# A change to a kernel

A Trainium2 kernel in Tile for eight cores. Each change is traced through the code before it is run; then its result is given, and at the end why.

## The inputs

From the reference program:

~~~python
D_MODEL = 1024
BATCH = 1
SEQ = 256
DEPTH = 2
HEAD_DIM = 64
D_MIX = D_MODEL
GROUP_W = D_MIX // 4
N_HEADS_A = GROUP_W // HEAD_DIM
N_HEADS_B = GROUP_W // HEAD_DIM
N_GROUPS_C = 4
N_GROUPS_D = 4
MOBA_BLOCK = 256
MOBA_TOPK = 3
QBLOCK = 128
ROPE_THETA = 500000.0
ROPE_DIM = HEAD_DIM // 4
SGU_CHUNK = 128
POOL_WINDOWS = (2, 4, 8, 16)
D_FF = 2816
CONV_WIDTH = 3
DN_ALPHA = (2 * DEPTH) ** 0.25
DN_BETA = (8 * DEPTH) ** -0.25
LN_EPS = 1e-5
IN_SIZES = (GROUP_W, GROUP_W, GROUP_W, GROUP_W, GROUP_W, GROUP_W, N_HEADS_B, GROUP_W, GROUP_W, GROUP_W)
IN_SPLITS = tuple(int(s) for s in np.cumsum(IN_SIZES)[:-1])
N_IN = int(sum(IN_SIZES))
kernel_name = "hybrid_moba_fox_sgu_pool_block"
_drawn_inputs = setup_float32
def setup_float32(seed: int = 0) -> dict:
    key = jax.random.key(0)
    ks = jax.random.split(key, 20)
    L = DEPTH
    nrm = jax.random.normal
    f32 = jnp.float32
    ch = GROUP_W // N_GROUPS_D
    return {
        'x': nrm(ks[0], (BATCH, SEQ, D_MODEL), f32),
        'w_in': nrm(ks[1], (L, D_MODEL, N_IN), f32) * D_MODEL ** -0.5,
        'b_forget': 3.0 + 0.1 * nrm(ks[2], (L, N_HEADS_B), f32),
        'sgu_ln_g': 1.0 + 0.05 * nrm(ks[3], (L, GROUP_W), f32),
        'sgu_ln_b': 0.02 * nrm(ks[4], (L, GROUP_W), f32),
        'sgu_w': nrm(ks[5], (L, N_GROUPS_C, SGU_CHUNK, SGU_CHUNK), f32) * SGU_CHUNK ** -0.5,
        'sgu_b': 1.0 + 0.1 * nrm(ks[6], (L, N_GROUPS_C, SGU_CHUNK), f32),
        'pool_w': nrm(ks[7], (L, N_GROUPS_D, ch, ch), f32) * ch ** -0.5,
        'pool_scale': 1.0 + 0.1 * nrm(ks[8], (L, GROUP_W), f32),
        'w_o': nrm(ks[9], (L, D_MIX, D_MODEL), f32) * D_MIX ** -0.5 * DN_BETA,
        'ln1_g': 1.0 + 0.05 * nrm(ks[10], (L, D_MODEL), f32),
        'ln1_b': 0.02 * nrm(ks[11], (L, D_MODEL), f32),
        'w_up': nrm(ks[12], (L, D_MODEL, 2 * D_FF), f32) * D_MODEL ** -0.5,
        'conv_w': nrm(ks[13], (L, CONV_WIDTH, 2 * D_FF), f32) * CONV_WIDTH ** -0.5,
        'conv_b': 0.02 * nrm(ks[14], (L, 2 * D_FF), f32),
        'w_down': nrm(ks[15], (L, D_FF, D_MODEL), f32) * D_FF ** -0.5 * DN_BETA,
        'ln2_g': 1.0 + 0.05 * nrm(ks[16], (L, D_MODEL), f32),
        'ln2_b': 0.02 * nrm(ks[17], (L, D_MODEL), f32),
    }
def setup_float32(seed=0):
    import zlib
    import numpy as np
    out = dict(_drawn_inputs(seed))
    spreads = {}
    factors = {'b_forget': 64.0,
     'sgu_ln_g': 8.0,
     'sgu_ln_b': 33.377,
     'sgu_b': 3.328,
     'pool_scale': 2.709,
     'conv_b': 6.606}
    for name, (base, spread) in spreads.items():
        noise = np.random.default_rng([zlib.crc32(name.encode()), seed]).standard_normal(out[name].shape)
        drawn = base * np.exp(spread * noise) if base else spread * noise
        out[name] = __import__('jax').numpy.asarray(drawn.astype(out[name].dtype))
    for name, factor in factors.items():
        out[name] = (out[name] * factor).astype(out[name].dtype)
    return out
def setup_inputs():
    return {k: jnp.asarray(v).astype(jnp.bfloat16) for k, v in setup_float32(0).items()}
~~~

## The kernel

This version passes the check below.

~~~python
import numpy as np
import ml_dtypes
import concourse.bass as bass
from concourse import mybir
BF = mybir.dt.bfloat16
F32 = mybir.dt.float32
ACT = mybir.ActivationFunctionType
ALU = mybir.AluOpType
AX = mybir.AxisListType
CORES = ("core_a", "core_b", "hbm")
GROUPS = [list(range(8))]
ALPHA = float(4 ** 0.25)
EPS = 1e-5
NEG = -1e30
NW = 353
NA = 225
NC = 97
CH = 352
JW = (128, 128, 96)
PE_CONV = {(0, 0), (1, 0), (2, 0), (2, 1)}
def input_shard_spec():
    return {
        "w_o": (None, None, CORES),
        "w_down": (None, None, CORES),
    }
def _constants():
    bf = ml_dtypes.bfloat16
    ident = np.eye(128, dtype=np.float32)
    q, k = np.meshgrid(np.arange(128), np.arange(128), indexing="ij")
    mask = np.where(k > q, NEG, 0.0).astype(np.float32)
    upper = (q <= k).astype(np.float32)
    shared = np.concatenate([ident, mask, -upper, -np.ones_like(upper), upper], axis=1).astype(bf)
    pools, rows = [], []
    pos = np.arange(256, dtype=np.float32)
    inv = np.float32(500000.0) ** (-np.arange(0, 16, 2, dtype=np.float32) / np.float32(16))
    ang = pos[:, None] * inv[None, :]
    cos, sin = np.cos(ang), np.sin(ang)
    for c in range(8):
        win = (2, 4, 8, 16)[c // 2]
        s, t = np.meshgrid(np.arange(256), np.arange(256), indexing="ij")
        band = ((s <= t) & (s > t - win)) / np.minimum(t + 1, win) - (s == t)
        pools.append(np.concatenate([band[:128], band[128:, 128:]], axis=1))
        if c < 4:
            cc = np.concatenate([cos, cos], axis=1)
            ss = np.concatenate([-sin, sin], axis=1)
            flag = 0.0
        else:
            cc = np.ones((256, 16), np.float32)
            ss = np.zeros((256, 16), np.float32)
            flag = 1.0
        cs = np.concatenate([cc, ss], axis=1)
        cs = np.stack([cs * 0.125, cs], axis=1)
        cs = cs.reshape(2, 128, 64).transpose(1, 0, 2).reshape(128, 128)
        ex = np.tile(np.array([[flag, -0.5, 0.125, 1.0]], np.float32), (128, 1))
        rows.append(np.concatenate([cs, ex], axis=1))
    return shared, np.stack(pools).astype(bf), np.stack(rows).astype(np.float32)
def kernel(tc, ins, outs):
    nc = tc.nc
    out = outs[0]
    V, S, T, P = nc.vector, nc.scalar, nc.tensor, nc.gpsimd
    shared_np, pool_np, core_np = _constants()
    shared_d = nc.inline_tensor(shared_np, name="c_shared")
    pool_d = nc.inline_tensor(pool_np, name="c_pool")
    core_d = nc.inline_tensor(core_np, name="c_core")
    with (
        tc.sbuf_pool(name="const", bufs=1) as cp,
        tc.sbuf_pool(name="wts", bufs=1) as wp,
        tc.sbuf_pool(name="xch", bufs=1) as xp,
        tc.sbuf_pool(name="work", bufs=2) as kp,
        tc.psum_pool(name="pbig", bufs=4) as pb,
        tc.psum_pool(name="ptr", bufs=2) as pt,
        tc.psum_pool(name="psm", bufs=1) as psm,
        tc.psum_pool(name="pdm", bufs=1) as pdm,
    ):
        yT = [xp.tile([128, 8, 256], BF, name=f"yT{l}") for l in range(2)]
        z1 = [xp.tile([128, 8, 256], BF, name=f"z1_{l}") for l in range(2)]
        z2 = [xp.tile([128, 8, 256], BF, name=f"z2_{l}") for l in range(2)]
        aT = [[xp.tile([JW[j], 8, 256], BF, name=f"aT{l}_{j}") for j in range(3)] for l in range(2)]
        sr = [xp.tile([128, 8, 6], F32, name=f"sr{n}") for n in range(4)]
        bufs = yT + z1 + z2 + aT[0] + aT[1] + sr
        with tc.manual_schedule(), tc.collective(replica_groups=GROUPS, shared_outs=[b[:] for b in bufs], sems=32) as cc:
            ld = nc.sync.dma_start
            la = nc.scalar.dma_start
            def after(dma, target, why="order"):
                tc.add_manual_dep(
                    dma.ins,
                    target.ins.name,
                    mybir.DependencyInfo(mybir.DependencyClass.Sync, mybir.DependencyReason.DATA),
                    reason=why,
                )
            apid = nc.scalar.partition_id()
            gpid = nc.gpsimd.partition_id()
            x_nat = cp.tile([128, 2, 1024], BF, name="x_nat")
            idt = cp.tile([128, 128], BF, name="idt")
            ld(out=x_nat[:, 0], in_=ins["x"][0, 0:128])
            ld(out=idt[:], in_=shared_d[:, 0:128])
            ld(out=x_nat[:, 1], in_=ins["x"][0, 128:256])
            ident = idt[:]
            pid = nc.sync.partition_id()
            warm_t = cp.tile([128, 256], BF, name="warm_t")
            V.memset(warm_t[:], 0.0)
            vpid = nc.vector.partition_id()
            S.preload_act_table_set("gelu_and_others")
            dm = pdm.tile([128, 256], F32, tag="dm", name="dm")
            def warm(n):
                for _ in range(n):
                    T.matmul(dm[:], lhsT=warm_t[:, 0:128], rhs=warm_t[:], start=True, stop=True)
            c32 = pid * 32
            grp = pid // 2
            qoff = pid * 64 + (pid // 4) * 512
            hb = pid % 4
            W = [wp.tile([128, 8, NW], BF, name=f"w_in{l}") for l in range(2)]
            Wo = [wp.tile([128, 8, 128], BF, name=f"w_o{l}") for l in range(2)]
            Wu = [wp.tile([128, 8, 2 * CH], BF, name=f"w_up{l}") for l in range(2)]
            Wd = [wp.tile([128, 8, 3, 128], BF, name=f"w_dn{l}") for l in range(2)]
            def in_cols(p):
                q = p * 64 + (p // 4) * 512
                return (
                    (0, 64, (p // 2) * 64 + 1796),
                    (64, 32, p * 32 + 1540),
                    (96, 1, p % 4 + 1536),
                    (225, 64, q),
                    (289, 64, q + 256),
                    (97, 64, q + 512),
                    (161, 64, (p // 2) * 64 + 2052),
                )
            def load_in(l, ks, eng, p):
                w = W[l]
                wi = ins["w_in"][l].rearrange("(r p) n -> p r n", p=128)
                cols = in_cols(p)
                return [eng.dma_start(out=w[:, :, cols[k][0] : cols[k][0] + cols[k][1]], in_=wi[:, :, bass.ds(cols[k][2], cols[k][1])]) for k in ks]
            def load_o(l):
                w = Wo[l]
                wo = ins["w_o"][l]
                return [
                    ld(out=w[0:64], in_=wo[0:512].rearrange("(r p) n -> p r n", p=64)),
                    ld(out=w[64:96], in_=wo[512:768].rearrange("(r p) n -> p r n", p=32)),
                    ld(out=w[96:128], in_=wo[768:1024].rearrange("(r p) n -> p r n", p=32)),
                ]
            def load_up(l):
                w = Wu[l]
                wu = ins["w_up"][l].rearrange("(r p) n -> p r n", p=128)
                return [
                    ld(out=w[:, q : q + 4, g * CH : (g + 1) * CH], in_=wu[:, q : q + 4, bass.ds(pid * CH + g * 2816, CH)])
                    for g in range(2)
                    for q in (0, 4)
                ]
            def load_down(l):
                w = Wd[l]
                wd = ins["w_down"][l].rearrange("(r c) n -> c r n", c=CH)
                return [ld(out=w[0:n, :, j], in_=wd[128 * j : 128 * j + n]) for j, n in enumerate(JW)]
            bfh = cp.tile([128, 2, 1], BF, name="bfh")
            bfb = cp.tile([128, 2, 1], F32, name="bfb")
            P.dma_start(out=bfh[:], in_=ins["b_forget"][:, bass.ds(gpid % 4, 1)].partition_broadcast(128))
            load_in(0, (0, 1, 2), nc.scalar, apid)
            load_in(0, (3, 4), nc.sync, pid)
            core = cp.tile([128, 132], F32, name="core")
            ld(out=core[:], in_=core_d[bass.ds(pid, 1)].rearrange("a p n -> p (a n)"))
            cs = core[:, 0:128].rearrange("p (i h n) -> p i h n", i=2, h=2)
            flag = core[:, 128:129]
            mhalf = core[:, 129:130]
            qsc = core[:, 130:132]
            cr = cp.tile([8, 2, CH], BF, name="cr")
            vr = cp.tile([64, 128], BF, name="vr")
            lngb = cp.tile([128, 2, 2, 32], BF, name="lngb")
            sgw = cp.tile([128, 2, 128], BF, name="sgw")
            bsr = cp.tile([1, 2, 128], BF, name="bsr")
            pm = cp.tile([128, 384], BF, name="pm")
            pw = cp.tile([64, 2, 32], BF, name="pw")
            sh = cp.tile([128, 512], BF, name="sh")
            mask = sh[:, 0:128]
            U2 = sh[:, 128:384]
            upper = sh[:, 384:512]
            psh = cp.tile([32, 2], BF, name="psh")
            psc = cp.tile([32, 2], F32, name="psc")
            gB = cp.tile([128, 2, 1024], BF, name="gB")
            gO = cp.tile([128, 128], BF, name="gO")
            for n, k in enumerate(("ln1_g", "ln1_b", "ln2_g", "ln2_b")):
                P.dma_start(out=vr[16 * n : 16 * n + 16], in_=ins[k].rearrange("l (r p) -> (l r) p", p=128))
            agrp = apid // 2
            la(out=bsr[:], in_=ins["sgu_b"][:, bass.ds(agrp, 1)].rearrange("l g t -> g l t"))
            la(
                out=pw[:],
                in_=ins["pool_w"].rearrange("l g c d -> c l g d")[:, :, bass.ds(agrp, 1), bass.ds((apid % 2) * 32, 32)].rearrange("c l g d -> c l (g d)"),
            )
            la(out=psh[:], in_=ins["pool_scale"][:, bass.ds(apid * 32, 32)].rearrange("l c -> c l"))
            for k, o, n in (("conv_w", 0, 6), ("conv_b", 6, 2)):
                src = ins[k].rearrange("l t c -> (l t) c") if n == 6 else ins[k]
                P.dma_start(out=cr[o : o + n], in_=src.rearrange("a (g c) -> a g c", g=2)[:, :, bass.ds(gpid * CH, CH)])
            for n, k in enumerate(("sgu_ln_g", "sgu_ln_b")):
                P.dma_start(out=lngb[:, n], in_=ins[k][:, bass.ds(gpid * 32, 32)].partition_broadcast(128))
            load_in(0, (5, 6), nc.sync, pid)
            ld(out=sh[:], in_=shared_d[:, 128:640])
            ld(out=sgw[:], in_=ins["sgu_w"].rearrange("l g t s -> t l g s")[:, :, bass.ds(grp, 1)].rearrange("t l g s -> t l (g s)"))
            ld(out=pm[:], in_=pool_d[bass.ds(pid, 1)].rearrange("a p n -> p (a n)"))
            load_up(0)
            load_o(0)
            sem_i = [0]
            def gather(dst, src, pat="R p f -> S p R f"):
                s = cc.sems[sem_i[0]]
                sem_i[0] += 1
                inc = cc.remote_dma_broadcast_einops(dst, src, remote_sem=s, repeat=pat)
                cc.wait_inc(s, inc, acquire=[dst])
            ones = cp.tile([128, 32], BF, name="ones")
            P.memset(ones[:], 1.0)
            onesk = cp.tile([128, 2], BF, name="onesk")
            P.memset(onesk[:, 0:1], -1.0 / 1024)
            P.memset(onesk[:, 1:2], 1.0 / 1024)
            warm(11)
            xT = cp.tile([128, 8, 256], BF, name="xT")
            for i in range(2):
                p = pt.tile([128, 8, 128], BF, tag="tr", name="xtp")
                for r in range(8):
                    T.transpose(p[:, r], x_nat[:, i, r * 128 : (r + 1) * 128], ident)
                V.tensor_copy(out=xT[:, :, i * 128 : (i + 1) * 128], in_=p[:])
                warm(1)
            V.tensor_copy(out=bfb[:], in_=bfh[:])
            warm(4)
            xa = [cp.tile([128, 256], BF, name=f"xa{n}") for n in range(4)]
            VT = cp.tile([128, 64], BF, name="VT")
            own = cp.tile([128, 4, 2], F32, name="own")
            owna = cp.tile([128, 4, 2], F32, name="owna")
            CV = cp.tile([128, 3, 16], F32, name="CV")
            wT = cp.tile([128, 2, 128], BF, name="wT")
            sgt = {}
            def prep_sgu():
                sgt["p"] = psm.tile([128, 2, 128], BF, tag="sm", name="wtp")
                for l in range(2):
                    T.transpose(sgt["p"][:, l], sgw[:, l], ident)
            def prep_sgu_v():
                V.tensor_tensor(out=wT[:], in0=sgt["p"][:], in1=upper.unsqueeze(1).to_broadcast([128, 2, 128]), op=ALU.mult)
            def prep_vt():
                sgt["v"] = pt.tile([128, 64], BF, tag="tr", name="vtp")
                T.transpose(sgt["v"][:], vr[:], ident[0:64, 0:64])
            def prep_conv():
                p = sgt["c"] = pb.tile([128, 512], F32, tag="big", name="cvp")[:, 0:24].bitcast(BF).rearrange("p (j n) -> p j n", j=3)
                for j in range(3):
                    for g in range(2):
                        T.transpose(p[0 : JW[j], j, 8 * g : 8 * g + 8], cr[:, g, 128 * j : 128 * j + JW[j]], ident[0:8, 0:8])
            def prep():
                V.tensor_scalar(out=xa[0][:].unsqueeze(1), in0=xT[:, bass.ds(vpid, 1)], scalar1=ALPHA, scalar2=None, op0=ALU.mult)
                V.tensor_copy(out=own[:].unsqueeze(3), in_=VT[:].rearrange("p (n l r) -> p n l r", n=4, l=2)[:, :, :, bass.ds(vpid, 1)])
                V.tensor_scalar(out=owna[:], in0=own[:], scalar1=ALPHA, scalar2=None, op0=ALU.mult)
                V.tensor_copy(out=CV[:, 0:2], in_=sgt["c"][:, 0:2])
                V.tensor_copy(out=CV[0:96, 2], in_=sgt["c"][0:96, 2])
            def conv_p(j, g, l, t):
                return CV[0 : JW[j], j, 8 * g + 3 * l + t : 8 * g + 3 * l + t + 1]
            def conv_bias(j, g, l):
                return CV[0 : JW[j], j, 8 * g + 6 + l : 8 * g + 7 + l]
            dg = {}
            def make_diag(l, split):
                for j, g in sorted(PE_CONV):
                    for t in range(3):
                        d = cp.tile([128, 128], BF, name=f"dg{l}{j}{g}{t}")
                        n = JW[j]
                        if split and j == 2:
                            S.activation(out=d[0:n, 0:n], in_=ident[0:n, 0:n], func=ACT.Copy, scale=conv_p(j, g, l, t))
                        else:
                            last = V.tensor_scalar(out=d[0:n, 0:n], in0=ident[0:n, 0:n], scalar1=conv_p(j, g, l, t), scalar2=None, op0=ALU.mult)
                        dg[l, j, g, t] = d
                return last
            fill = []
            def filler(n):
                for _ in range(n):
                    if fill:
                        fill.pop(0)()
                    else:
                        warm(1)
            def flush():
                while fill:
                    fill.pop(0)()
            def srow_part(o, w, a, n, base, l):
                gb = VT[:, base : base + 32].rearrange("p (t l r) -> p t l r", t=2, l=2)
                hold = {}
                def step(r):
                    def go():
                        if r == 0:
                            hold["p"] = pb.tile([2, n], F32, tag="big", name="srp")
                        T.matmul(hold["p"][:], lhsT=gb[:, :, l, r], rhs=w[:, r, a : a + n], start=(r == 0), stop=(r == 7))
                        if r == 7:
                            S.copy(out=o[:, a : a + n], in_=hold["p"][:])
                    return go
                fill.extend(step(r) for r in range(8))
            zc = [None] * 4
            def post(zps, n, l, dst, mm, ordr=(0, 1), fills=(5, 3)):
                zc[n] = kp.tile([128, 256], BF, name="zc")
                zq = kp.tile([128, 256], BF, name="zq")
                zg = kp.tile([128, 256], BF, name="zg")
                st = kp.tile([128, 2, 3], F32, name="st")
                su = kp.tile([128, 2, 2], F32, name="su")
                gi = 0 if n % 2 == 0 else 2
                hh = [slice(i * 128, (i + 1) * 128) for i in range(2)]
                if n == 3:
                    for i, h in enumerate(hh):
                        mm(i)
                        V.tensor_tensor(out=zg[:, h], in0=zps[i], in1=gO[:], op=ALU.mult)
                        gather(dst[:, :, h], zg[:, h])
                        S.activation(out=zc[n][:, h], in_=zps[i], func=ACT.Copy, accum_out=su[:, i, 0:1])
                        S.activation(out=zq[:, h], in_=zps[i], func=ACT.Square, accum_out=su[:, i, 1:2])
                    V.tensor_scalar(out=st[:, :, 0], in0=su[:, :, 0], scalar1=-1.0 / 1024, scalar2=None, op0=ALU.mult)
                    V.tensor_scalar(out=st[:, :, 1:3], in0=su[:], scalar1=1.0 / 1024, scalar2=None, op0=ALU.mult)
                else:
                    def sq(h):
                        V.tensor_tensor(out=zq[:, h], in0=zc[n][:, h], in1=zc[n][:, h], op=ALU.mult)
                    for k, i in enumerate(ordr):
                        h = hh[i]
                        mm(i)
                        V.tensor_scalar(out=zg[:, h], in0=zps[i], scalar1=own[:, gi, l : l + 1], scalar2=None, op0=ALU.mult)
                        gather(dst[:, :, h], zg[:, h])
                        if k:
                            sq(hh[ordr[0]])
                        V.tensor_copy(out=zc[n][:, h], in_=zps[i])
                    sq(hh[ordr[1]])
                    stp = psm.tile([128, 2, 3], F32, tag="sm", name="stp")
                    filler(fills[0])
                    for k, i in enumerate(ordr):
                        h = hh[i]
                        T.matmul(stp[:, i, 0:2], lhsT=zc[n][:, h], rhs=onesk[:], start=True, stop=True)
                        T.matmul(stp[:, i, 2:3], lhsT=zq[:, h], rhs=onesk[:, 1:2], start=True, stop=True)
                        if k == 0:
                            filler(fills[1])
                    V.tensor_copy(out=st[:], in_=stp[:])
                gather(sr[n][:], st[:].rearrange("p i q -> p (i q)"))
            def stats(n):
                red = kp.tile([128, 2, 3], F32, name="red")
                V.tensor_reduce(out=red[:].rearrange("p i q -> p (i q)"), in_=sr[n][:].rearrange("p r q -> p q r"), axis=AX.X, op=ALU.add)
                var = kp.tile([128, 2], F32, name="var")
                for i in range(2):
                    V.scalar_tensor_tensor(out=var[:, i : i + 1], in0=red[:, i, 0:1], scalar=red[:, i, 1:2], in1=red[:, i, 2:3], op0=ALU.mult, op1=ALU.add)
                V.tensor_scalar(out=var[:], in0=var[:], scalar1=0.0, scalar2=EPS, op0=ALU.max, op1=ALU.add)
                lv = kp.tile([128, 2], F32, name="lv")
                S.activation(out=lv[:], in_=var[:], func=ACT.Ln)
                rs = kp.tile([128, 2], F32, name="rs")
                if n == 3:
                    std = kp.tile([128, 2], F32, name="std")
                    S.activation(out=std[:], in_=lv[:], func=ACT.Exp, scale=0.5)
                    S.activation(out=rs[:], in_=lv[:], func=ACT.Exp, scale=-0.5)
                    return red, rs, std
                S.activation(out=rs[:], in_=lv[:], func=ACT.Exp, scale=-0.5)
                sb = kp.tile([128, 2, 6], BF, name="sb")
                S.activation(out=sb[:, :, 1], in_=lv[:], func=ACT.Exp, scale=0.5)
                V.tensor_copy(out=sb[:, :, 0], in_=red[:, :, 0])
                V.tensor_copy(out=sb[:, :, 2], in_=rs[:])
                V.tensor_tensor(out=sb[:, :, 4], in0=red[:, :, 0], in1=rs[:], op=ALU.mult)
                V.tensor_tensor(out=sb[:, :, 3], in0=rs[:], in1=sb[:, :, 2], op=ALU.subtract)
                return rs, sb
            def rows(sb, on_act):
                p = pt.tile([2, 256], F32, tag="tr", name="rowp")
                for i in range(2):
                    T.matmul(p[:, i * 128 : (i + 1) * 128], lhsT=sb[:, i, 0:2], rhs=ident, start=True, stop=True)
                o = kp.tile([2, 256], BF, name="rows")
                (S.copy if on_act else V.tensor_copy)(out=o[:], in_=p[:])
                return o
            def bcast_r(sb, on_act):
                p = psm.tile([128, 256], F32, tag="sm", name="bcp")
                for i in range(2):
                    h = slice(i * 128, (i + 1) * 128)
                    for q in range(2):
                        T.matmul(p[:, h], lhsT=sb[:, i, 2 + q : 3 + q].to_broadcast([128, 128]), rhs=ident, start=(q == 0), stop=(q == 1))
                rb = kp.tile([128, 256], F32, name="rb")
                (S.copy if on_act else V.tensor_copy)(out=rb[:], in_=p[:])
                return rb
            def bcast_m(sb):
                p = pt.tile([128, 256], F32, tag="tr", name="bcm")
                for i in range(2):
                    T.matmul(p[:, i * 128 : (i + 1) * 128], lhsT=sb[:, i, 4:5].to_broadcast([128, 128]), rhs=ident, start=True, stop=True)
                nb = kp.tile([128, 256], F32, name="nb")
                S.copy(out=nb[:], in_=p[:])
                return nb
            def residual(n, l, rb, nb, e=P):
                t = kp.tile([128, 256], F32, name="xt1")
                e.tensor_tensor(out=t[:], in0=zc[n][:], in1=rb[:], op=ALU.mult)
                t2 = kp.tile([128, 256], F32, name="xt2")
                e.tensor_tensor(out=t2[:], in0=t[:], in1=nb[:], op=ALU.add)
                gi = 0 if n % 2 == 0 else 2
                e.tensor_scalar(out=xa[n + 1][:], in0=t2[:], scalar1=owna[:, gi, l : l + 1], scalar2=owna[:, gi + 1, l : l + 1], op0=ALU.mult, op1=ALU.add)
            sIn = cp.tile([2, NW], BF, name="sIn")
            sU = [cp.tile([2, 2 * CH], BF, name=f"sU{l}") for l in range(2)]
            half = [slice(0, 128), slice(128, 256)]
            def mixer(l, xin):
                w = W[l]
                zb = [pb.tile([128, 512], F32, tag="big", name=f"zb{i}") for i in range(2)]
                za = [pb.tile([128, 512], F32, tag="big", name=f"za{i}") for i in range(2)]
                gt = kp.tile([128, 2, 96], BF, name="gt")
                f = kp.tile([128, 2], F32, name="f")
                dpb = kp.tile([128, 2, 64], BF, name="dpb")
                vb = kp.tile([128, 2, 64], BF, name="vb")
                qkb = kp.tile([128, 2, 2, 64], BF, name="qkb")
                qkT = kp.tile([64, 2, 256], BF, name="qkT")
                bs = kp.tile([128, 2, 6], F32, name="bs")
                mv = kp.tile([128, 2, 2], F32, name="mv")
                ve = kp.tile([128, 2], F32, name="ve")
                rv = kp.tile([128, 2], F32, name="rv")
                vh = kp.tile([128, 2, 32], F32, name="vh")
                vg = kp.tile([128, 2, 32], F32, name="vg")
                vn = kp.tile([128, 2, 32], BF, name="vn")
                af = kp.tile([128, 2], F32, name="af")
                ef = kp.tile([128, 2], F32, name="ef")
                lg = kp.tile([128, 2], F32, name="lg")
                lf = kp.tile([128, 2], F32, name="lf")
                lh = kp.tile([128, 2, 2], BF, name="lh")
                def zmm(t, i, o, a, b, corr=False):
                    for r in range(8):
                        mm = T.matmul(t[i][:, o : o + b - a], lhsT=xin[:, r, half[i]], rhs=w[:, r, a:b], start=(r == 0), stop=(r == 7 and l == 0))
                    if l and corr:
                        zcorr(t, i, o, a, b)
                    return mm
                def zcorr(t, i, o, a, b):
                    T.matmul(t[i][:, o : o + b - a], lhsT=mrow[:, half[i]], rhs=sIn[:, a:b], start=False, stop=True)
                def forget_a():
                    V.scalar_tensor_tensor(out=af[:], in0=f[:], scalar=-1.0, in1=f[:], op0=ALU.mult, op1=ALU.max)
                    S.preload_act_table_set("natural_log_exp_and_others")
                    S.activation(out=ef[:], in_=af[:], func=ACT.Exp, scale=-1.0)
                    S.activation(out=lg[:], in_=ef[:], func=ACT.Ln, bias=1.0)
                def forget_b(p=None):
                    V.scalar_tensor_tensor(out=lf[:], in0=f[:], scalar=0.0, in1=lg[:], op0=ALU.min, op1=ALU.subtract)
                    V.tensor_scalar(out=lh[:, 0], in0=lf[:], scalar1=flag, scalar2=None, op0=ALU.mult)
                    if p is not None:
                        qk_evac(0, p)
                    V.scalar_tensor_tensor(out=lh[:, 1], in0=lf[:], scalar=flag, in1=lh[:, 0], op0=ALU.mult, op1=ALU.subtract)
                def gelu():
                    for i in range(2):
                        S.activation(out=gt[:, i], in_=za[i][:, 0:96], func=ACT.Gelu, scale=r1[i])
                    for i in range(2 * (1 - l)):
                        S.activation(out=f[:, i : i + 1], in_=za[i][:, 96:97], func=ACT.Identity, scale=r1[i], bias=bfb[:, l])
                def gate_bn(i):
                    V.bn_stats(out=bs[:, i], in_=gt[:, i, 0:64])
                def gate_ag():
                    for i in range(2):
                        V.bn_aggr(out=mv[:, i], in_=bs[:, i])
                    V.tensor_scalar(out=ve[:], in0=mv[:, :, 1], scalar1=EPS, scalar2=None, op0=ALU.add)
                    P.tensor_tensor(out=rv[:], in0=ve[:], in1=mhalf.to_broadcast([128, 2]), op=ALU.pow)
                def gate_norm2():
                    own_c = bass.ds((gpid % 2) * 32, 32)
                    for i in range(2):
                        P.tensor_scalar(out=vh[:, i], in0=gt[:, i, own_c], scalar1=mv[:, i, 0:1], scalar2=rv[:, i : i + 1], op0=ALU.subtract, op1=ALU.mult)
                    P.tensor_tensor(out=vg[:], in0=vh[:], in1=lngb[:, 0, l].unsqueeze(1).to_broadcast([128, 2, 32]), op=ALU.mult)
                    P.tensor_tensor(out=vn[:], in0=vg[:], in1=lngb[:, 1, l].unsqueeze(1).to_broadcast([128, 2, 32]), op=ALU.add)
                def rope(i):
                    qk = zb[i][:, 0:128].rearrange("p (h d) -> p h d", h=2)
                    t1 = kp.tile([128, 2, 16], F32, name="t1")
                    t2 = kp.tile([128, 2, 16], F32, name="t2")
                    V.tensor_tensor(out=t1[:], in0=qk[:, :, 0:16], in1=cst[:, i, :, 0:16], op=ALU.mult)
                    V.tensor_tensor(out=t2[:, :, 0:8], in0=qk[:, :, 8:16], in1=cst[:, i, :, 16:24], op=ALU.mult)
                    V.tensor_tensor(out=t2[:, :, 8:16], in0=qk[:, :, 0:8], in1=cst[:, i, :, 24:32], op=ALU.mult)
                    V.tensor_tensor(out=qkb[:, i, :, 16:64], in0=qk[:, :, 16:64], in1=qk_s[i].unsqueeze(2).to_broadcast([128, 2, 48]), op=ALU.mult)
                    V.tensor_tensor(out=qkb[:, i, :, 0:16], in0=t1[:], in1=t2[:], op=ALU.add)
                def qk_trans(i):
                    qkp = pt.tile([64, 2, 128], BF, tag="tr", name="qkp")
                    for h in range(2):
                        T.transpose(qkp[:, h], qkb[:, i, h], ident)
                    return qkp
                def qk_evac(i, qkp, eng=V.tensor_copy):
                    eng(out=qkT[:, :, half[i]], in_=qkp[:])
                def vd(i):
                    S.activation(out=dpb[:, i], in_=za[i][:, 161:225], func=ACT.Copy, scale=r1[i])
                    S.activation(out=vb[:, i], in_=za[i][:, 97:161], func=ACT.Copy, scale=r1[i])
                cst, qk_s, r1 = cs, [qsc, qsc], [1.0, 1.0]
                uT = kp.tile([32, 256], BF, name="uT")
                pdT = kp.tile([64, 256], BF, name="pdT")
                nm = kp.tile([128, 2], F32, name="nm")
                pr = kp.tile([128, 384], BF, name="pr")
                sm = kp.tile([128, 2], F32, name="sm")
                yd = kp.tile([32, 256], BF, name="yd")
                yc = kp.tile([32, 256], BF, name="yc")
                rc = kp.tile([128, 2], F32, name="rc")
                prT = kp.tile([128, 384], BF, name="prT")
                ya = kp.tile([64, 256], BF, name="ya")
                rng = ((0, 128), (128, 384))
                ps = {}
                def u_trans():
                    ps["u"] = psm.tile([32, 2, 128], BF, tag="sm", name="up_")
                    for i in range(2):
                        T.transpose(ps["u"][:, i], gt[:, i, 64:96], ident)
                def u_evac():
                    S.copy(out=uT[:], in_=ps["u"][:].rearrange("p a b -> p (a b)"))
                def score_tiles():
                    ps[1] = pb.tile([128, 512], F32, tag="big", name="S1")[:, 0:256]
                    ps[0] = pb.tile([128, 512], F32, tag="big", name="S0")[:, 0:128]
                def bias1():
                    S1 = ps[1]
                    T.matmul(S1, lhsT=lh[:, 0, 0:1].to_broadcast([128, 128]), rhs=U2, start=True, stop=False)
                    T.matmul(S1, lhsT=lh[:, 1, 0:1].to_broadcast([128, 128]), rhs=U2, start=False, stop=False)
                    T.matmul(S1[:, 128:256], lhsT=ident, rhs=mask, start=False, stop=False)
                    for n in range(2):
                        T.matmul(S1[:, 128:256], lhsT=lh[:, n, 1:2].to_broadcast([128, 128]), rhs=U2[:, 0:128], start=False, stop=False)
                def bias0():
                    S0 = ps[0]
                    T.matmul(S0, lhsT=ident, rhs=mask, start=True, stop=False)
                    for n in range(2):
                        T.matmul(S0, lhsT=lh[:, n, 0:1].to_broadcast([128, 128]), rhs=U2[:, 0:128], start=False, stop=False)
                def qk(i):
                    n = 128 * (i + 1)
                    T.matmul(ps[i], lhsT=qkT[:, 0, half[i]], rhs=qkT[:, 1, 0:n], start=False, stop=True)
                def rmax(i):
                    V.tensor_reduce(out=nm[:, i : i + 1], in_=ps[i], axis=AX.X, op=ALU.max, negate=True)
                def expo(i):
                    a, b = rng[i]
                    S.activation(out=pr[:, a:b], in_=ps[i], func=ACT.Exp, bias=nm[:, i : i + 1], scale=1.0, accum_out=sm[:, i : i + 1])
                def norm(i):
                    a, b = rng[i]
                    V.reciprocal(out=rc[:, i : i + 1], in_=sm[:, i : i + 1])
                    V.tensor_scalar(out=pr[:, a:b], in0=pr[:, a:b], scalar1=rc[:, i : i + 1], scalar2=None, op0=ALU.mult)
                def ptrans_t(i):
                    a, b = rng[i]
                    pp = ps["p", i] = pt.tile([128, 256], BF, tag="tr", name="pp")
                    for q in range(i + 1):
                        T.transpose(pp[:, 128 * q : 128 * q + 128], pr[:, a + 128 * q : a + 128 * q + 128], ident)
                def ptrans_v(i):
                    a, b = rng[i]
                    V.tensor_copy(out=prT[:, a:b], in_=ps["p", i][:, 0 : b - a])
                def attend(i):
                    a, b = rng[i]
                    op = pt.tile([64, 128], F32, tag="tr", name="op")
                    for q in range(i + 1):
                        T.matmul(op[:], lhsT=vb[:, q], rhs=prT[:, a + 128 * q : a + 128 * q + 128], start=(q == 0), stop=(q == i))
                    V.tensor_copy(out=ya[:, half[i]], in_=op[:])
                    gather(yT[l][0:64, :, half[i]], ya[:, half[i]])
                def pool_mm():
                    ps["d"] = pb.tile([128, 512], F32, tag="big", name="dp_")[0:64, 0:256]
                    T.matmul(ps["d"], lhsT=dpb[:, 0], rhs=pm[:, 0:256], start=True, stop=False)
                    T.matmul(ps["d"][:, 128:256], lhsT=dpb[:, 1], rhs=pm[:, 256:384], start=False, stop=True)
                    S.copy(out=pdT[:], in_=ps["d"])
                def pool_out():
                    dq = pb.tile([128, 512], F32, tag="big", name="dq")[0:32, 0:256]
                    T.matmul(dq, lhsT=pw[:, l], rhs=pdT[:], start=True, stop=True)
                    S.activation(out=yd[:], in_=dq, func=ACT.Copy, scale=psc[:, l : l + 1])
                    gather(yT[l][96:128], yd[:])
                def gate_mm():
                    mp = ps["m"] = psm.tile([32, 2, 128], F32, tag="sm", name="mp")
                    for q in range(2):
                        T.matmul(mp[:, q], lhsT=ones[0:1, 0:32], rhs=bsr[:, l], start=True, stop=False)
                        T.matmul(mp[:, q], lhsT=vn[:, q], rhs=wT[:, l], start=False, stop=True)
                def gate_out():
                    V.tensor_tensor(out=yc[:], in0=ps["m"][:].rearrange("p a b -> p (a b)"), in1=uT[:], op=ALU.mult)
                    gather(yT[l][64:96], yc[:])
                if l == 0:
                    mms = [zmm(za, i, 0, 0, NC) for i in range(2)]
                else:
                    mms = [zmm(za, i, 0, 0, NA) for i in range(2)]
                if l == 0:
                    gelu()
                    warm(3)
                    u_trans()
                    warm(5)
                    gate_bn(0)
                    gate_bn(1)
                    gate_ag()
                    gate_norm2()
                    forget_a()
                    u_evac()
                    for i in range(2):
                        zmm(zb, i, 0, NA, NW)
                    rope(0)
                    forget_b()
                    prep_vt()
                    qkp = [qk_trans(0)]
                    qk_evac(0, qkp[0], S.copy)
                    S.copy(out=VT[:], in_=sgt["v"][:])
                    rope(1)
                    zmm(za, 0, NC, NC, NA)
                    vd(0)
                    qkp.append(qk_trans(1))
                    qk_evac(1, qkp[1])
                    score_tiles()
                    prep_sgu()
                    prep_sgu_v()
                    bias1()
                    bias0()
                    qk(1)
                    qk(0)
                    gate_mm()
                    zmm(za, 1, NC, NC, NA)
                    srow_part(sU[0], Wu[0], 0, CH, 0, 0)
                    srow_part(sU[0], Wu[0], CH, CH, 0, 0)
                else:
                    after(load_up(1)[0], mms[0])
                    load_o(1)
                    rs, sb = stats(1)
                    S.preload_act_table_set("gelu_and_others")
                    rqk = kp.tile([128, 2, 2], F32, name="rqk")
                    V.tensor_tensor(out=rqk[:], in0=rs[:].unsqueeze(2).to_broadcast([128, 2, 2]), in1=qsc.unsqueeze(1).to_broadcast([128, 2, 2]), op=ALU.mult)
                    csr = kp.tile([128, 2, 2, 32], F32, name="csr")
                    V.tensor_tensor(out=csr[:], in0=cs, in1=rs[:].unsqueeze(2).unsqueeze(3).to_broadcast([128, 2, 2, 32]), op=ALU.mult)
                    mrow = rows(sb, False)
                    cst, qk_s = csr[:], [rqk[:, 0], rqk[:, 1]]
                    r1 = [rs[:, i : i + 1] for i in range(2)]
                    zmm(zb, 0, 0, NA, NW)
                    for i in range(2):
                        zcorr(za, i, 0, 0, NA)
                    gelu()
                    zcorr(zb, 0, 0, NA, NW)
                    zmm(zb, 1, 0, NA, NW)
                    zcorr(zb, 1, 0, NA, NW)
                    u_trans()
                    rope(0)
                    qkp = [qk_trans(0)]
                    for i in range(2):
                        gate_bn(i)
                        V.tensor_scalar(out=f[:, i : i + 1], in0=za[i][:, 96:97], scalar1=r1[i], scalar2=bfb[:, l], op0=ALU.mult, op1=ALU.add)
                    forget_a()
                    u_evac()
                    vd(0)
                    vd(1)
                    gate_ag()
                    gate_norm2()
                    rope(1)
                    warm(3)
                    qkp.append(qk_trans(1))
                    forget_b(qkp[0])
                    qk_evac(1, qkp[1])
                    warm(3)
                    score_tiles()
                    bias1()
                    bias0()
                    qk(1)
                    qk(0)
                    srow_part(sU[1], Wu[1], 0, CH, 0, 1)
                    srow_part(sU[1], Wu[1], CH, CH, 0, 1)
                    filler(2)
                    gate_mm()
                rmax(1)
                rmax(0)
                if l == 0:
                    gate_out()
                expo(1)
                expo(0)
                if l == 0:
                    vd(1)
                    V.tensor_copy(out=psc[:], in_=psh[:])
                else:
                    pass
                norm(1)
                norm(0)
                if l == 0:
                    filler(4)
                ptrans_t(1)
                ptrans_v(1)
                if l:
                    gate_out()
                pool_mm()
                filler(2)
                ptrans_t(0)
                ptrans_v(0)
                pool_out()
                attend(1)
                attend(0)
                if l == 0:
                    prep_conv()
                else:
                    rb1 = bcast_r(sb, True)
                    nb1 = bcast_m(sb)
                    residual(1, 0, rb1, nb1, V)
                    filler(6)
                if l == 0:
                    prep()
                    after(load_in(1, (1, 2), nc.sync, pid)[0], make_diag(0, True))
                    filler(6)
                zps = [pb.tile([128, 512], F32, tag="big", name="zo")[:, 0:128] for i in range(2)]
                def mm(i):
                    for r in range(8):
                        T.matmul(zps[i], lhsT=Wo[l][:, r], rhs=yT[l][:, r, half[i]], start=(r == 0), stop=False)
                    T.matmul(zps[i], lhsT=ident, rhs=xa[2 * l][:, half[i]], start=False, stop=True)
                post(zps, 2 * l, l, z1[l], mm, (1, 0), (5, 0))
                filler(1)
            def ffn(l):
                zin = z1[l]
                wu = Wu[l]
                hp = [pb.tile([128, 2, 256], F32, tag="big", name=f"hp{j}") for j in range(2)]
                hp2 = [pb.tile([128, 512], F32, tag="big", name=f"hp2{i}")[:, 0:256].rearrange("p (g t) -> p g t", g=2) for i in range(2)]
                ac = [kp.tile([128, 256], BF, name=f"ac{j}") for j in range(3)]
                hs = [[kp.tile([128, 256], BF, name=f"hs{g}") for g in range(2)] for j in range(3)]
                def up(j, g, r, h):
                    o = slice(g * CH + 128 * j, g * CH + 128 * j + JW[j])
                    if j == 2:
                        return T.matmul(hp2[h.start // 128][0 : JW[j], g], lhsT=wu[:, r, o], rhs=zin[:, r, h], start=(r == 0 and g == 0), stop=False)
                    first = r == 0 and g == 0 and (j == 1 or h.start != 0)
                    return T.matmul(hp[j][0 : JW[j], g, h], lhsT=wu[:, r, o], rhs=zin[:, r, h], start=first, stop=False)
                def corr(j, i=None):
                    for g in range(2):
                        o = slice(g * CH + 128 * j, g * CH + 128 * j + JW[j])
                        if j == 2:
                            T.matmul(hp2[i][0 : JW[j], g], lhsT=sU[l][:, o], rhs=mrow[:, half[i]], start=False, stop=(g == 1))
                        else:
                            T.matmul(hp[j][0 : JW[j], g], lhsT=sU[l][:, o], rhs=mrow[:], start=False, stop=(g == 1))
                def scale(j, a, b):
                    n = JW[j]
                    for g in (1, 0):
                        src = hp2[a // 128][0:n, g] if j == 2 else hp[j][0:n, g, a:b]
                        V.tensor_tensor(out=hs[j][g][0:n, a:b], in0=src, in1=rb[0:n, a:b], op=ALU.mult)
                def conv(j, g, a, b):
                    n = JW[j]
                    t = hs[j][g]
                    if (j, g) in PE_CONV:
                        ps = (pt.tile([128, 256], F32, tag="tr", name="cvps") if a == 0 else pb.tile([128, 256], F32, tag="big", name="cvps"))
                        T.matmul(ps[0:n, a:b], lhsT=dg[l, j, g, 2][0:n, 0:n], rhs=t[0:n, a:b], start=True, stop=False)
                        for k in (1, 0):
                            a2 = max(a, 2 - k)
                            T.matmul(ps[0:n, a2:b], lhsT=dg[l, j, g, k][0:n, 0:n], rhs=t[0:n, a2 - (2 - k) : b - (2 - k)], start=False, stop=(k == 0))
                        return ps
                    c = kp.tile([128, 256], F32, name=f"cv{g}")
                    S.activation(out=c[0:n, a:b], in_=t[0:n, a:b], func=ACT.Identity, bias=conv_bias(j, g, l), scale=conv_p(j, g, l, 2))
                    for k in (1, 0):
                        a2 = max(a, 2 - k)
                        V.scalar_tensor_tensor(out=c[0:n, a2:b], in0=t[0:n, a2 - (2 - k) : b - (2 - k)], scalar=conv_p(j, g, l, k), in1=c[0:n, a2:b], op0=ALU.mult, op1=ALU.add)
                    return c
                def act(j, cg, cv, a, b):
                    n = JW[j]
                    sg = kp.tile([128, 256], BF, name="sg")
                    S.activation(out=sg[0:n, a:b], in_=cg[0:n, a:b], func=ACT.Silu, bias=conv_bias(j, 0, l) if (j, 0) in PE_CONV else 0.0)
                    if (j, 1) in PE_CONV:
                        res = V.scalar_tensor_tensor(out=ac[j][0:n, a:b], in0=cv[0:n, a:b], scalar=conv_bias(j, 1, l), in1=sg[0:n, a:b], op0=ALU.add, op1=ALU.mult)
                    else:
                        res = V.tensor_tensor(out=ac[j][0:n, a:b], in0=cv[0:n, a:b], in1=sg[0:n, a:b], op=ALU.mult)
                    gather(aT[l][j][:, :, a:b], ac[j][0:n, a:b])
                    return res
                full = slice(0, 256)
                for h in half[::-1]:
                    for r in range(8):
                        for g in range(2):
                            mm = up(0, g, r, h)
                            if h.start and r == 0 and g == 0:
                                first = mm
                        if h.start == 0 and r == 3:
                            rs, sb = stats(2 * l)
                            mrow = rows(sb, True)
                            S.preload_act_table_set("silu_and_others")
                            rb = bcast_r(sb, False)
                after(load_down(l)[0], first)
                if l == 0:
                    load_in(1, (0, 5), nc.sync, pid)
                else:
                    ld(out=gO[:], in_=ins["ln2_g"][1:2, bass.ds(pid * 128, 128)].partition_broadcast(128).rearrange("p a d -> p (a d)"))
                    for n, k in enumerate(("ln2_g", "ln2_b")):
                        ld(out=gB[:, n], in_=ins[k][1:2].partition_broadcast(128).rearrange("p a d -> p (a d)"))
                flush()
                corr(0)
                for r in range(8):
                    up(1, 0, r, full)
                scale(0, 0, 256)
                cv = conv(0, 1, 0, 256)
                cg = conv(0, 0, 0, 256)
                t = act(0, cg, cv, 0, 256)
                nb = bcast_m(sb)
                residual(2 * l, l, rb, nb)
                if l == 0:
                    after(load_in(1, (6, 3), nc.sync, pid)[0], t)
                for r in range(8):
                    up(1, 1, r, full)
                corr(1)
                scale(1, 0, 256)
                for r in range(8):
                    up(2, 0, r, half[0])
                for r in range(8):
                    up(2, 1, r, half[0])
                cv = conv(1, 1, 0, 256)
                cg = conv(1, 0, 0, 256)
                act(1, cg, cv, 0, 256)
                corr(2, 0)
                scale(2, 0, 128)
                for r in range(8):
                    for g in range(2):
                        up(2, g, r, half[1])
                corr(2, 1)
                scale(2, 128, 256)
                zd = []
                def down(j, r, i, **kw):
                    a, w = aT[l][j][:, r, half[i]], Wd[l][0 : JW[j], r, j]
                    if l == 1:
                        a, w = w, a
                    if not zd:
                        zd.extend(pb.tile([128, 512], F32, tag="big", name="zd")[:, 0:128] for _ in range(2))
                    T.matmul(zd[i], lhsT=w, rhs=a, **kw)
                fill.extend((lambda r=r, i=i: down(0, r, i, start=(r == 0), stop=False)) for r in range(8) for i in range(2))
                cc2 = []
                for h in half:
                    cc2.append([conv(2, g, h.start, h.stop) for g in range(2)])
                    filler(4)
                for h, (cg, cv) in zip(half, cc2):
                    t = act(2, cg, cv, h.start, h.stop)
                if l == 0:
                    after(load_in(1, (4,), nc.sync, pid)[0], t)
                S.preload_act_table_set("natural_log_exp_and_others")
                if l == 0:
                    make_diag(1, False)
                flush()
                for i in range(2):
                    a, w = xa[2 * l + 1][:, half[i]], ident
                    if l == 1:
                        a, w = w, a
                    T.matmul(zd[i], lhsT=w, rhs=a, start=False, stop=False)
                for r in range(8):
                    for i in range(2):
                        down(1, r, i, start=False, stop=False)
                warm(4)
                def mm(i):
                    for r in range(8):
                        down(2, r, i, start=False, stop=(r == 7))
                if l == 0:
                    srow_part(sIn, W[1], 0, NW, 32, 0)
                post(zd, 2 * l + 1, l, z2[l], mm, (0, 1), (5, 0))
                if l == 0:
                    flush()
                    warm(1)
                else:
                    warm(9)
            mixer(0, xT)
            ffn(0)
            mixer(1, z2[0])
            ffn(1)
            U = {}
            zf = z2[1][:].rearrange("p r (i f) -> p i r f", i=2)
            r4 = lambda ap: ap.rearrange("p (r f) -> p r f", f=128)
            for i in range(2):
                for c in range(2):
                    U[i, c] = pb.tile([128, 512], F32, tag="big", name="fu")
                    T.matmul(r4(U[i, c][:]), lhsT=ident, rhs=zf[:, i, 4 * c : 4 * c + 4], start=True, stop=False)
                warm(4 - i)
            red, rs, std = stats(3)
            dn = kp.tile([128, 3, 128], BF, name="dn")
            for i in range(2):
                V.tensor_scalar(out=dn[:, i], in0=ident, scalar1=red[:, i, 0:1], scalar2=None, op0=ALU.mult)
            V.tensor_scalar(out=dn[:, 2], in0=ident, scalar1=std[:, 1:2], scalar2=None, op0=ALU.mult)
            res = kp.tile([128, 2, 2, 512], BF, name="res")
            cols = [slice(512 * c, 512 * c + 512) for c in range(2)]
            for i in range(2):
                for c in range(2):
                    T.matmul(U[i, c][:], lhsT=dn[:, i], rhs=gB[:, 0, cols[c]], start=False, stop=(i == 0))
            for c in range(2):
                T.matmul(U[1, c][:], lhsT=dn[:, 2], rhs=gB[:, 1, cols[c]], start=False, stop=True)
            for c in range(2):
                V.scalar_tensor_tensor(out=res[:, 0, c], in0=U[0, c][:], scalar=rs[:, 0:1], in1=gB[:, 1, cols[c]], op0=ALU.mult, op1=ALU.add)
                S.activation(out=res[:, 1, c], in_=U[1, c][:], func=ACT.Copy, scale=rs[:, 1:2])
                for i in range(2):
                    ld(out=out[0, i * 128 : (i + 1) * 128, cols[c]], in_=res[:, i, c])
~~~

## The check

Each version is built for the chip and then run in the instruction-level simulator with its race detector on. The run must end, and the outputs must be finite and agree with the reference within bounds. A version can fail by a data race, a semaphore race, a deadlock, NaN or inf, wrong values, a read of memory that it has not written, or a refusal by the build. The simulator fills memory that was never written with NaN and refuses most reads of bytes that still belong to an earlier tile. Tile gives a tile its slot at its first write; tiles of one tag take their slots in the order in which the code first writes them, while other ready work may be reordered; a deadlock over slots is found when the kernel is built. The race detector takes semaphore waits and drains, with what follows from them, as order. Queue order serves between TensorE's matmuls and transposes, except in the row-tile case below; on another engine it does not order a compute instruction's write after an earlier compute instruction's read, whatever the distance. It also counts as data races, when nothing orders them, two engines on one PSUM bank and 32-partition quadrant, reads included; two matmuls from different row tiles of one tiling mode into one bank and quadrant; and two Pool instructions in which different Q7 cores both read or both write the same 16 partitions, the cores being counted from each operand's start partition. A wait on an engine's compute instruction covers its earlier compute instructions. Most reads of SBUF or PSUM bytes last written under another tensor's name are refused, padding included.

## Change 1, to the kernel above

~~~diff
--- before.py
+++ after.py
@@ -17,7 +17,8 @@
 NC = 97
 CH = 352
 JW = (128, 128, 96)
-PE_CONV = {(0, 0), (1, 0), (2, 0), (2, 1)}
+PE_CONV = {(1, 0), (2, 0), (2, 1)}
+POOL_CONV = {(0, 0)}
 def input_shard_spec():
     return {
         "w_o": (None, None, CORES),
@@ -240,9 +241,10 @@
             def prep():
                 V.tensor_scalar(out=xa[0][:].unsqueeze(1), in0=xT[:, bass.ds(vpid, 1)], scalar1=ALPHA, scalar2=None, op0=ALU.mult)
                 V.tensor_copy(out=own[:].unsqueeze(3), in_=VT[:].rearrange("p (n l r) -> p n l r", n=4, l=2)[:, :, :, bass.ds(vpid, 1)])
-                V.tensor_scalar(out=owna[:], in0=own[:], scalar1=ALPHA, scalar2=None, op0=ALU.mult)
+                mark = V.tensor_scalar(out=owna[:], in0=own[:], scalar1=ALPHA, scalar2=None, op0=ALU.mult)
                 V.tensor_copy(out=CV[:, 0:2], in_=sgt["c"][:, 0:2])
                 V.tensor_copy(out=CV[0:96, 2], in_=sgt["c"][0:96, 2])
+                return mark
             def conv_p(j, g, l, t):
                 return CV[0 : JW[j], j, 8 * g + 3 * l + t : 8 * g + 3 * l + t + 1]
             def conv_bias(j, g, l):
@@ -653,8 +655,8 @@
                     residual(1, 0, rb1, nb1, V)
                     filler(6)
                 if l == 0:
-                    prep()
-                    after(load_in(1, (1, 2), nc.sync, pid)[0], make_diag(0, True))
+                    after(load_in(1, (1, 2), nc.sync, pid)[0], prep())
+                    make_diag(0, True)
                     filler(6)
                 zps = [pb.tile([128, 512], F32, tag="big", name="zo")[:, 0:128] for i in range(2)]
                 def mm(i):
@@ -700,9 +702,10 @@
                         return ps
                     c = kp.tile([128, 256], F32, name=f"cv{g}")
                     S.activation(out=c[0:n, a:b], in_=t[0:n, a:b], func=ACT.Identity, bias=conv_bias(j, g, l), scale=conv_p(j, g, l, 2))
+                    e = P if (j, g) in POOL_CONV else V
                     for k in (1, 0):
                         a2 = max(a, 2 - k)
-                        V.scalar_tensor_tensor(out=c[0:n, a2:b], in0=t[0:n, a2 - (2 - k) : b - (2 - k)], scalar=conv_p(j, g, l, k), in1=c[0:n, a2:b], op0=ALU.mult, op1=ALU.add)
+                        e.scalar_tensor_tensor(out=c[0:n, a2:b], in0=t[0:n, a2 - (2 - k) : b - (2 - k)], scalar=conv_p(j, g, l, k), in1=c[0:n, a2:b], op0=ALU.mult, op1=ALU.add)
                     return c
                 def act(j, cg, cv, a, b):
                     n = JW[j]
@@ -792,7 +795,6 @@
                 for r in range(8):
                     for i in range(2):
                         down(1, r, i, start=False, stop=False)
-                warm(4)
                 def mm(i):
                     for r in range(8):
                         down(2, r, i, start=False, stop=(r == 7))
~~~

### Trace

1. The hunks in order.
 - `PE_CONV` loses (0, 0), and `POOL_CONV = {(0, 0)}` is new. This affects `make_diag`, `conv` and `act`.
 - `prep` now returns `mark`, the instruction that writes `owna`.
 - In `mixer(0)`, `load_in(1, (1, 2), ...)` hangs on `prep()`'s mark instead of on the last Vector diagonal of `make_diag(0, True)`, which follows as a plain call.
 - `conv` picks `e = P` for (0, 0). Two `scalar_tensor_tensor` per layer go to Pool, over `hs0`, `CV` and a tile named `cv0` in pool `kp`.
 - `warm(4)` before the last `mm` of `ffn` is gone. It touched the `dm` bank only.

2. Does `make_diag` still define what it returns and what others read? `sorted(PE_CONV)` is now (1,0), (2,0), (2,1). With `split` true, (1,0) runs three Vector `tensor_scalar`, so `last` is bound, and j = 2 goes to `S.activation`. With `split` false all nine go to Vector. The return is unused in both calls. `dg[l, 0, 0, t]` is no longer made; its only reader is inside `if (j, g) in PE_CONV`, which (0,0) now skips. No KeyError arises.

3. Does the bias for (0,0) get applied once? Before, the matmul path had no bias and `act` added it in the Silu. Now `c` is written by Identity with `bias=conv_bias(0, 0, l)` and `scale=conv_p(0, 0, l, 2)`. In `act` the expression `conv_bias(j, 0, l) if (j, 0) in PE_CONV else 0.0` gives 0.0. It is applied once. The (0,1) side stays out of `PE_CONV`, so `act(0)` still takes the `tensor_tensor` branch.

4. Loop by hand for (0,0), a = 0, b = 256, n = 128. Identity writes c[0:128, 0:256]. For k = 1, a2 = 1: c[1:256] += w1 * t[0:255], 255 columns on each side. For k = 0, a2 = 2: c[2:256] += w0 * t[0:254], 254 on each side. Column 0 has tap 2 only and column 1 has taps 2 and 1, matching the old matmuls with the same a2. All 256 columns are written before Silu reads `cg[0:n, a:b]`. The accumulation is in fp32 with fp32 taps, at least as fine as the bf16 diagonals.

5. Are the operands legal on Pool? The Trainium skill's PSUM page says GpSimd cannot touch PSUM. `t` is `hs[0][0]`, from `kp`, SBUF bf16; `c` is from `kp`, SBUF fp32; `conv_p` slices `CV`, in `cp`, SBUF fp32 [128, 1]. None is PSUM. Pool already runs `tensor_scalar` with pointer scalars of this dtype in `residual`. Whether `scalar_tensor_tensor` is offered on Pool, the Trainium skill does not say; nothing printed forbids it, so a small risk is left here.

6. Could the two Pool steps race? The k = 0 step reads and rewrites columns 2..255 that k = 1 wrote. The Trainium skill's GPSIMD page warns that a Pool instruction reading partitions which a different core wrote can read stale bytes. Here `c`, `t` and `CV` all start at partition 0 with 128 rows, so core k handles rows 16k..16k+15 in both. The later `residual` on Pool also starts at partition 0 throughout. The Tile context tracks RAW, WAR and WAW for these tiles and makes the semaphores, including ACT to Pool (Identity to k = 1) and Pool to ACT (k = 0 to Silu). In each step `in1` and `out` are the same pattern, so each element is read at the place where it is written.

7. Slots of `hs0`: three tiles per layer are on `bufs=2`. First writes are `scale(0)`, `scale(1)`, `scale(2, 0, 128)`. The third needs `hs[0][0]` released, whose accessors are now Vector (writer), ACT and Pool. Vector's `act(0)` product already depends on Silu, which depends on the second Pool step, and precedes `scale(2)` in code. The release is therefore reachable with no cycle. In layer 1 the first `hs0` takes the slot of `hs[1][0]`, whose matmul readers come earlier.

8. Slots of `cv0`: unused before, now one tile per layer, two slots, so there is no reuse. Its 1024 B times two is 2048 B, against six dropped diagonals of 256 B, 1536 B. Growth is about 0.5 KiB per partition; no total is needed.

9. Slots of `tr` (two): in `ffn` the order was rowp, cvps(0,0), bcm, cvps(1,0), cvps(2,0), cvps(2,1). Now it is rowp, bcm, cvps(1,0), cvps(2,0), cvps(2,1). bcm is freed by the `nb` copy; cvps(1,0) by Silu of `act(1)`, before cvps(2,1) needs that slot. cvps(2,0) and (2,1) are freed in `act(2)` before `mixer(1)` needs rowp. The `big` tag is not altered, because the old (0,0) call had a = 0.

10. Queue cycles? ACT runs Identity for (0,1), Identity for (0,0), Silu (waiting for Pool), then the `nb` copy. Pool runs k = 1, k = 0, then `residual`, which waits for `nb`. Pool's two steps wait only on Identity, `hs0` and `CV`. Every wait points backwards in code. Which queue issues the `gather` is not printed; its place in code order is unchanged, after the product.

11. The moved dependency. Arguments evaluate left to right, so the load is traced before `prep()`, just as it was before `make_diag` earlier. The load on the SP queue now waits for the `owna` write, which needs `own`, hence `VT`, copied by ACT much earlier. Does anything needed for `owna` sit behind this load on SP? `load_down(0)` and later loads come after, and they feed only the ffn. Nor does the earlier start overwrite live bytes: the load writes `W[1]` columns 64..96, first written there and read first by `srow_part(sIn, ...)` and `mixer(1)`, through tracked deps. Loads `(0, 5)`, `(6, 3)` and `(4,)` cover the other columns, as before.

12. Do the `CV` copies after the mark lose a guard? `make_diag`, Identity and Pool read `CV`, a tracked tile, each with its own dependency on the Vector copies. Row coverage: j = 0 uses `CV[:, 0]`, written over 128 rows.

13. `warm(4)` removed: `dm` has no reader, and no wait is attached to it. The matmuls `down(1)` and `down(2)` remain on TensorE in order, with `start`/`stop` unchanged.

14. Weighing: no fault closes against the change. The riskiest new access is Pool's second `scalar_tensor_tensor` reading `c` just written by the first; `c[0:n, a2:b]`, starting at partition 0 in both under tracked deps, closes it. The remainder is whether the builder accepts this op on Pool. The forecast is a pass.

Verdict before the run: it passes the check (chance of passing: 86 in 100).

### Result

The version was refused by the build.

~~~text
ValueError: I-661: Engine Pool is invalid for TensorScalarPtr instruction. Must be DVE. A scalar_tensor_tensor runs only on the Vector engine (DVE), and the compiler refuses the program. Use nc.vector.scalar_tensor_tensor
~~~

## Trying a fix

The error refuses I-661, a TensorScalarPtr instruction on engine Pool, because a scalar_tensor_tensor runs only on the Vector engine. In `conv`, `e = P if (j, g) in POOL_CONV else V` selects Pool for (0, 0), and `e.scalar_tensor_tensor(...)` is then issued there for k = 1 and k = 0, in both layers. The line choosing `e` set it off; all other calls of this operation are on `V`. A repair has to keep the two taps on Pool while computing each multiply and add with operations Pool accepts. `residual` already runs `tensor_scalar` with a [128, 1] scalar and `tensor_tensor` there. Splitting each tap into a product tile and an addition into `c` does so; sending the call back to `V` would undo the move.

~~~diff
--- before.py
+++ after.py
@@ -703,8 +703,12 @@
                     c = kp.tile([128, 256], F32, name=f"cv{g}")
                     S.activation(out=c[0:n, a:b], in_=t[0:n, a:b], func=ACT.Identity, bias=conv_bias(j, g, l), scale=conv_p(j, g, l, 2))
-                    e = P if (j, g) in POOL_CONV else V
                     for k in (1, 0):
                         a2 = max(a, 2 - k)
-                        e.scalar_tensor_tensor(out=c[0:n, a2:b], in0=t[0:n, a2 - (2 - k) : b - (2 - k)], scalar=conv_p(j, g, l, k), in1=c[0:n, a2:b], op0=ALU.mult, op1=ALU.add)
+                        if (j, g) in POOL_CONV:
+                            tap = kp.tile([128, 256], F32, name="tap")
+                            P.tensor_scalar(out=tap[0:n, a2:b], in0=t[0:n, a2 - (2 - k) : b - (2 - k)], scalar1=conv_p(j, g, l, k), scalar2=None, op0=ALU.mult)
+                            P.tensor_tensor(out=c[0:n, a2:b], in0=c[0:n, a2:b], in1=tap[0:n, a2:b], op=ALU.add)
+                        else:
+                            V.scalar_tensor_tensor(out=c[0:n, a2:b], in0=t[0:n, a2 - (2 - k) : b - (2 - k)], scalar=conv_p(j, g, l, k), in1=c[0:n, a2:b], op0=ALU.mult, op1=ALU.add)
                     return c
                 def act(j, cg, cv, a, b):
~~~

Pool now gets only operation kinds it already runs in this kernel, on SBUF operands that start at partition 0, so the Q7 cores keep to their own rows. The new tag `tap` has two slots of 1024 B, 2048 B per partition, and four tiles in all; each is released by its addition. Queue cycles stay absent, since the additions wait only on earlier work. A second fault hidden by the build refusal is the main risk left, and it is small. Chance of passing: 90 in 100.

The patched version passed the check.

The run confirms that Pool accepts the split taps and that the moved load and the dropped `warm(4)` pass beside them; the patched version was not run on a chip. The patch cures the fault and keeps the taps of (0, 0) on Pool. It gives up the fused form: two Pool instructions per tap instead of one, and 2048 B per partition for `tap`. No other printed call needs mending.

## Why change 1 failed

The rule that decides the case is the build's: `scalar_tensor_tensor` belongs to the Vector engine alone, wherever its operands lie. Before the change (0, 0) stood in `PE_CONV`, so `conv` returned from the matmul branch, and the tap line, written with `V`, served only the pairs outside `PE_CONV`, (0, 1) and (1, 1). No ordering, space or value matters in the refusal, since no program is produced.

The trace in hindsight. Step 5 went wrong. It checked that `t`, `c` and `CV` lie in SBUF, and then leaned for the legality of the instruction on "Pool already runs `tensor_scalar` with pointer scalars". That is a different instruction, so it settles nothing about `scalar_tensor_tensor`. The step closed on "nothing printed forbids it", the absence of a rule, and step 14 carried the doubt into a pass.

The printed code gave a warning. Every `scalar_tensor_tensor` in the kernel before the change is on `V`. In `residual`, which runs on Pool by default, the work is done with `tensor_tensor`, `tensor_tensor` and `tensor_scalar`, the two kinds of instruction that the patched version uses. This does not state the rule, but it was ground for a much lower chance.

Step 11 says of `load_down(0)` and the later loads that "they feed only the ffn", which is too narrow: the later SP loads also bring other columns of `W[1]`, and `load_o(1)`, for `mixer(1)`, and `gO` and `gB` for the end of the kernel. None of them feeds `owna`, so its conclusion stands, and the patched version passes with the load moved.

To carry over. When a change moves an instruction to another engine, check that this very instruction is allowed there, apart from where its operands live. On Pool, `scalar_tensor_tensor` is refused by the build, even though `tensor_tensor` and `tensor_scalar` are accepted there.
